# A change to a kernel

A Trainium2 kernel in raw Bass. Each change is traced through the code before it is run; then its result is given, and at the end why.

## The inputs

From the reference program:

~~~python
D_MODEL = 1024
BATCH = 1
SEQ = 256
DEPTH = 1
GLA_HEADS = 4
GLA_DK = 128
GLA_DV = 256
GLA_RANK = 16
GLA_TAU = 16.0
GLA_CHUNK = 64
GLA_QK = GLA_HEADS * GLA_DK
GLA_V = GLA_HEADS * GLA_DV
SGU_GROUPS = 8
SGU_CH = D_MODEL // SGU_GROUPS
SGU_W = SGU_GROUPS * SGU_CH
SGU_CHUNK = 128
PEER_HEADS = 8
PEER_NKEYS = 128
PEER_NEXP = PEER_NKEYS * PEER_NKEYS
PEER_DQ = 256
PEER_TOPK = 16
PEER_BLOCK = 128
EPS = 1e-6
IN_SIZES = (GLA_QK, GLA_QK, GLA_V, GLA_V, GLA_RANK, SGU_W, SGU_W, D_MODEL, D_MODEL)
IN_WIDTH = sum(IN_SIZES)
IN_SPLITS = [int(s) for s in np.cumsum(IN_SIZES)[:-1]]
DEPTH_2 = 2
GRID_W = 64
CTX_LEN = 256
ROPE_THETA = 10000.0
Q_BLOCK = 128
MLA_HEADS = 4
MLA_Q_RANK = 256
MLA_KV_RANK = 128
MLA_NOPE = 64
MLA_ROPE = 32
MLA_V = 64
DIFF_HEADS = 4
DIFF_QK = 32
DIFF_V = 2 * DIFF_QK
GQA_HEADS = 8
GQA_KV_HEADS = 2
GQA_DIM = 64
GQA_GROUP = GQA_HEADS // GQA_KV_HEADS
MIX_WIDTH = MLA_HEADS * MLA_V + DIFF_HEADS * DIFF_V + GQA_HEADS * GQA_DIM
def setup_inputs(seed=0):
    out = dict(first_inputs(seed))
    for name, value in second_inputs(seed + 1).items():
        if name != "x":
            out[name + "_2"] = value
    return out
def setup_inputs(seed=0):
    import zlib
    import numpy as np
    out = dict(_drawn_inputs(seed))
    spreads = {}
    factors = {'b_ada': 4.124,
     'norm1_w': 8.0,
     'w_alpha_up': 2.741,
     'b_alpha': 8.0,
     'gla_norm_w': 8.0,
     'sgu_ln_w': 8.0,
     'sgu_ln_b': 8.0,
     'sgu_b': 8.0,
     'norm2_w': 8.0,
     'peer_w_q': 8.0,
     'peer_keys1': 8.0,
     'peer_keys2': 8.0,
     'peer_down': 8.0,
     'peer_up': 8.0,
     'final_norm_w': 2.899,
     'g_attn_pre_2': 2.919,
     'g_mla_q_2': 8.0,
     'g_mla_kv_2': 6.572,
     'lambda_q2_2': 4.18,
     'lambda_k2_2': 7.059,
     'g_diff_sub_2': 24.616,
     'g_gqa_q_2': 8.0,
     'g_gqa_k_2': 8.0,
     'g_ffn_post_2': 2.893,
     'g_attn_post_2': 4.615,
     'lambda_q1_2': 8.0,
     'lambda_k1_2': 8.0}
    for name, (base, spread) in spreads.items():
        noise = np.random.default_rng([zlib.crc32(name.encode()), seed]).standard_normal(out[name].shape)
        drawn = base * np.exp(spread * noise) if base else spread * noise
        out[name] = __import__('jax').numpy.asarray(drawn.astype(out[name].dtype))
    for name, factor in factors.items():
        out[name] = (out[name] * factor).astype(out[name].dtype)
    return out
~~~

## The kernel

This version passes the check below. Parts that the changes do not touch are left out, as marked.

~~~python
from contextlib import ExitStack
import numpy as np
import concourse.bass as bass
from concourse import mybir
ALU = mybir.AluOpType
ACT = mybir.ActivationFunctionType
AX = mybir.AxisListType
F32 = mybir.dt.float32
F32R = mybir.dt.float32r
U32 = mybir.dt.uint32
P = 128
EPS = 1e-6
# ... lines 13 to 19 left out
NF = 22
LAG = 2
# ... lines 22 to 71 left out
STAGE = {
    "sil": "mod", "ada": "mod", "adt": "mod", "mods": "mod", "A1": "mod", "A2": "mod",
    "norm_a": "norm", "norm_b": "norm", "nT": "norm",
# ... lines 75 to 79 left out
    "pick": "topk", "selT": "topk",
    "oh": "gate", "g": "gate", "pe": "early", "pl": "peer", "pm": "peer", "pd": "peer", "pu": "peer", "peer_out": "peer",
}
def chunk_keys(step):
    kind, a = step[0], step[1:]
    halves = lambda *k, n=1024: [k + ((c * n, (c + 1) * n),) for c in range(2)]
    if kind == "ada":
# ... lines 87 to 95 left out
    if kind == "pd" or (kind == "pe" and a[1] == 0):
        return [("peer", a[0], (0, 1024))]
    if kind == "pu":
        return [("peer", a[0], (1024, 2048))]
# ... lines 100 to 106 left out
    if kind == "fy":
        return [("ffd", a[0], a[2], (0, 1024))]
    return []
def ada_steps(m, groups):
    out, before = [], None
    for g in groups:
        for c in range(4):
            out.append(("ada", m, g, c))
            if c == 0 and before is not None:
                out.append(("adt", m, before))
        before = g
    return out + [("adt", m, before)]
def qkv_steps(l, s, full):
    t = (l, s, "a")
    out = [("nT", t, i, k) for i in range(2) for k in range(2)]
    out += [("pj", l, s, 7)] + [("pj", l, s, 0)] * full + [("scl", l, s, "k")] + [("scl", l, s, "q")] * full
    out += [("pj", l, s, j) for j in ((4, 5, 6) if full else (6,))]
    out += [("lr1", l, s, "k"), ("lr2", l, s, "k", 0), ("lr2", l, s, "k", 1), ("kpe", l, s), ("gn", l, s)]
    out += [("tr", l, s, "ka", i) for i in range(2)] + [("pj", l, s, 3)]
    if full:
        out += [("lr1", l, s, "q"), ("lr2", l, s, "q", 0), ("lr2", l, s, "q", 1), ("qpe", l, s)]
    out += [("tr", l, s, n, i) for n in (("kk", "pg", "qa") if full else ("kk",)) for i in range(2)]
    out += [("pj", l, s, j) for j in ((1, 2) if full else (2,))]
    return out + [("rd", l, s)] + [("tr", l, s, "pd", i) for i in range(2)]
def make_units():
    out = [(1, h, i, u) for h in range(4) for i in range(2) for u in range(2)]
    return out + [(k, h, i, 1) for k, heads in ((0, 4), (2, 8)) for h in range(heads) for i in range(2)]
UNITS = make_units()
def head_of(n):
    return UNITS[n][1] + {1: 0, 0: 4, 2: 8}[UNITS[n][0]]
def attend_steps(l, s):
    out = []
    for n in range(48):
        out += [("as", l, s, n)] * (n < 40) + [("nm", l, s, n - 2)] * (2 <= n < 42)
        if 4 <= n < 44 and UNITS[n - 4][3]:
            out.append(("at", l, s, n - 4))
        if 6 <= n < 46 and UNITS[n - 6][2:] == (1, 1):
            out.append(("av", l, s, head_of(n - 6)))
        if 8 <= n < 48 and UNITS[n - 8][2:] == (1, 1) and UNITS[n - 8][0] != 1 and UNITS[n - 8][1] % 2:
            out.append(("ao", l, s, head_of(n - 8) // 2 - 2))
        out += [("df_a", l, s)] * (n == 24) + [("df_b", l, s)] * (n == 27) + [("dT", l, s)] * (n == 30)
    return out
def out_steps(l, s):
    return ([("gB", l, s, "a", h) for h in range(2)] + [("op", l, s, j) for j in range(4)] +
            [("an_a", l, s, "a"), ("an_b", l, s, "a")])
def pre_steps(l, s):
    t = (l, s, "f")
    out = [("norm_k", t), ("norm_b", t)] + [("nT", t, i, k) for i in range(2) for k in range(2)]
    return out + [("gB", l, s, "f", h) for h in range(2)]
def ffn_steps(l, s):
    out = []
    for j in range(NF + LAG):
        out += [("fh", l, s, j, n) for n in range(2)] * (j < NF) + [("fs", l, s, j)] * (j < NF)
        out += [("fy", l, s, j - LAG)] * (j >= LAG)
# ... lines 161 to 167 stand in the diff
    ta, tb = sum(ca), sum(cb)
    out, i, j, da, db = [], 0, 0, 0.0, 0.0
    while i < len(a) or j < len(b):
        if j == len(b) or (i < len(a) and da / ta <= db / tb):
            out.append(a[i])
            da += ca[i]
            i += 1
        else:
            out.append(b[j])
            db += cb[j]
            j += 1
    return out
# ... lines 180 to 186 stand in the diff
    mix = []
    for j in range(4):
        mix += [("v", j), ("decay", j)]
    mix += [("sv", 0), ("decay", 4), ("sv", 1), ("decay", 5), ("sv", 2), ("sv", 3)]
    mix += [("ktT", i) for i in range(2)] + [("su", 0), ("ln", 0)] + [("AT", i) for i in range(2)]
    mix += [("S", 0, 0), ("S", 0, 1), ("su", 1), ("ln", 1), ("S", 1, 0), ("S", 1, 1), ("su", 2), ("ln", 2)]
    mix += [("S", 2, 0), ("S", 2, 1), ("su", 3), ("ln", 3)]
    mix += [("o", i, j) for i in range(2) for j in range(2)] + [("on",), ("r", 0)]
    mix += [("sgu", i, j) for i in range(2) for j in range(2)]
    mix += [("r", j) for j in range(1, 4)] + [("ga", j) for j in range(4)] + [("gb", j) for j in range(4)]
    n = 0
    for k, step in enumerate(mix):
        plan.append(step)
        if step[0] in ("v", "sv", "su", "r", "ga", "gb"):
            n += 2
            while fill and n > 0:
                plan.append(fill.pop(0))
                n -= 1
    plan += fill + [("merge", 0), ("merge", 1)] + [("gB1", h) for h in range(2)]
    plan += [("mT", i, h) for i in range(2) for h in range(2)] + [("wout", j) for j in range(4)]
    def take(k):
        got, late[:] = late[:k], late[k:]
        return got
    early = [("pe", j, q) for j in range(NA) for q in range(4)]
    def soon(k, parts=4):
        got, early[:] = early[:k * parts], early[k * parts:]
        return got
    plan += [("top_in",), ("norm_a", "h2"), ("norm_b", "h2")]
    plan += [("nT", "h2", i, k) for i in range(2) for k in range(2)]
    for h in range(8):
        plan += [("wq", h)] + [("t16", h - 1, 0)] * (h > 0) + soon(1, 2) + [("t16", h - 1, 1)] * (h > 0) + soon(1, 2)
        plan += [("sc", h)]
    plan += soon(1) + [("t16", 7, 0)] + soon(1) + [("t16", 7, 1), ("IF",)]
    for i in range(2):
        plan += [("cand", i)] + soon(2)
        for q in range(4):
            plan += [("top2", i, q)] + soon(3 if q < 3 else 2)
        for q, tiles in enumerate((2, 2, 2, 2, 1, 1)):
            plan += [("pick", i, q)] + soon(tiles)
        plan += [("selT", i)]
    rest, n = len(early), 0
    plan += [("oh", 0), ("oh", 1), ("oh", 2)]
    for t in range(128):
        plan += [("g", t)] + [("oh", t + 3)] * (t + 3 < 128)
        while n < rest and (n + 1) * 128 <= (t + 1) * rest:
            plan += soon(1, 1)
            n += 1
    plan += [("pl", j) for j in range(2)] + take(4)
# ... lines 235 to 241 stand in the diff
    ctx += qkv_steps(0, 1, True)
# ... lines 243 to 249 stand in the diff
    plan += [("norm_k", (1, 0, "a")), ("norm_b", (1, 0, "a"))] + qkv_steps(1, 0, True) + attend_steps(1, 0)
    return plan + out_steps(1, 0) + pre_steps(1, 0) + ffn_steps(1, 0) + [("done",)]
PLAN = make_plan()
ORDER, CHUNKS = [], {}
for _step in PLAN:
    _keys = chunk_keys(_step)
    CHUNKS[_step] = list(range(len(ORDER), len(ORDER) + len(_keys)))
    ORDER += _keys
def program(nc, dram, out_d, xs_d, as_d, T):
    with ExitStack() as st:
        T.begin(nc, st)
        def sb(name, words, dt=F32, where=st):
            return where.enter_context(nc.sbuf_tensor(name, [P, words], dt))
        def v2(ap, a):
            return ap.rearrange("p (a b) -> p a b", a=a)
        RAW = sb("RAW", NRAW * 1024)
        SPL = sb("SPL", NSPL * 2048, F32R)
        HH, HL = sb("HH", 2048, F32R), sb("HL", 2048, F32R)
        WHL = sb("WHL", 3 * 512, F32R)
        CS = sb("CS", 48, F32R)
        cols, cons = sb("cols", NCOL), sb("cons", NCON)
        MOD, AB, ST = sb("MOD", 240), sb("AB", 176), sb("ST", 320)
        TMP = sb("TMP", 2816)
        R = sb("R", 28672)
        early = ExitStack()
        EXT = sb("EXT", 4096, where=early)
        early.close()
        HCH, HCL = sb("HCH", 2048, F32R), sb("HCL", 2048, F32R)
        bk = [st.enter_context(nc.psum_tensor(f"bk{i}", [P, 512], F32)) for i in range(8)]
        H = ((v2(HH[:, :], 8), v2(HL[:, :], 8)), (v2(HCH[:, :], 8), v2(HCL[:, :], 8)))
        col = {n: cols[:, o:o + w] for n, (o, w) in COLS.items()}
        con = {n: cons[:, o:o + w] for n, (o, w) in CONS.items()}
        ident, iota = con["ident"], con["iota"]
        def source(key):
            a = dram[key[0]]
            for k in key[1:-1]:
                a = a[k]
            lo, hi = key[-1]
# ... lines 288 to 297 left out
        def ps(*key):
            return bk[T.bank.get(key, 0)][:, :]
# ... lines 300 to 306 left out
        MODS = {("ada",): (CS[:, 0:16], 1, col["b_ada"], MOD[:, 0:48]),
                ("ada2", 0): (CS[:, 16:48], 2, col["b_ada2a"], MOD[:, 48:144]),
                ("ada2", 1): (CS[:, 16:48], 2, col["b_ada2b"], MOD[:, 144:240])}
# ... lines 310 to 314 left out
        mods = {}
        for l in range(2):
            for s in range(2):
                m = MOD[:, 48 + 96 * l + 48 * s:96 + 96 * l + 48 * s]
                n = 16 * (2 + 4 * l + 2 * s)
                mods[(l, s)] = dict(m=m, A=AB[:, n:n + 8], ga=AB[:, n + 8:n + 16], FA=AB[:, n + 16:n + 24],
# ... lines 321 to 354 left out
        for i in range(2):
            t = dict(cand=room(2048), tv=room(128), tp=room(128).bitcast(U32), gt=room(128))
            t["side"] = [dict(pu=room(128).bitcast(U32), pf=room(128), res=room(128), oh=room(2048)) for _ in range(2)]
# ... lines 358 to 422 left out
        def turned_after(l, s, n):
            if n == "pd":
                return T.at("pd", l, s) if s == 0 else T.at("out", ("pj", l, s, 2))
            if n == "qa":
                return T.at("qa", l, s) if s == 0 else T.at("out", ("lr2", l, s, "q", 1))
# ... lines 428 to 454 left out
        for l, s in ((0, 0), (0, 1), (1, 0), (1, 1)):
            m, q = mods[(l, s)], QS[(l, s)]
# ... lines 457 to 459 left out
        def ss_of(t):
            s = NORM[t]["s"]
            known = ("norm_k", t) in CHUNKS
            return stat(6 if known else 0, 2, s), stat(2, 2, s), stat(4, 2, s)
        hidden = {}
        for step in PLAN:
            if step[0] in ("pm", "pd", "fs"):
                hidden[step[1:] if step[0] == "fs" else ("peer",) + step[1:]] = len(hidden)
# ... lines 468 to 473 left out
        def hid_act(key):
            n = hidden[key]
            if key[0] == "peer":
# ... lines 477 to 490 left out
        def gpsimd_program(e):
# ... lines 492 to 532 left out
            def c_in():
                pool.wait_ge(T.at("mul", ("peer", 99)), T.at("saved"))
# ... lines 535 to 546 left out
            def scl(l, s, n):
                off = 56 if n == "k" else 62
                power(stat(off + 2, 2, s), stat(off, 2, s), 2, "scl", l, s, n)
# ... lines 550 to 552 left out
            def an_a(l, s, k):
# ... lines 554 to 556 left out
            steps = {"sil": sil, "norm_a": norm, "norm_k": norm, "mix_in": mix_in, "AT": at_, "ln": ln, "on": on,
                     "top_in": top_in, "c_in": c_in, "nT": nT, "scl": scl, "gn": gn,
                     "an_a": an_a, "df_a": df_a}
# ... lines 560 to 564 left out
        def scalar_program(e):
# ... lines 566 to 593 left out
            def ada(m, g, c):
                if c == 3:
                    key = ("ada", m, g)
# ... lines 597 to 602 left out
            def norm_a(t):
# ... lines 604 to 607 left out
            def nT(t, i, k):
# ... lines 609 to 611 left out
                if k == 0:
                    key = ("nT", t, i, 0)
                    act.wait_ge(T.at("full", key), {"h1": T.at("A1"), "h2": T.at("A2")}.get(t) or T.at("mods", t[0]))
# ... lines 615 to 683 left out
            def pick(i, q):
# ... lines 685 to 723 left out
            def pl(j):
                act.wait_ge(T.at("kept", j), T.at("full", ("g", 63)))
                hidden_free(("peer", j))
                e.dma_start(hid_act(("peer", j)), as_d[j]).then_inc(*T.up(f"d_again{j % 3}", 16, [("gelu", j)]))
            def pm(j):
                hidden_hi(("peer", j))
            def pd(j):
                key = ("peer", j)
                act.wait_ge(T.at("full", ("pd", j)))
                hidden_free(key)
                A(hid_act(key), ps("pd", j)[:, 0:256], ACT.Gelu, ("out", ("pd", j)), ("gelu", j))
                hidden_hi(key)
            def gB2_(h):
                act.wait_ge(T.at("mul", ("peer", 99)))
                spread(("gB2", h), gB2[:, h * 512:(h + 1) * 512])
            def lam():
# ... lines 740 to 762 left out
            def scl(l, s, n):
# ... lines 764 to 767 left out
            def lr1(l, s, n):
# ... lines 769 to 772 left out
                if n == "q":
                    act.wait_ge(T.at("full", ("lr2", l, s, "k", 1)))
                for k in range(kc):
                    A(aT3[:, k, :], ps(*key)[:, k * 256:(k + 1) * 256], ACT.Identity, ("out", key), scale=gcol[:, k:k + 1])
            def lr2(l, s, n, i):
                if n == "q":
                    key = ("lr2", l, s, n, i)
# ... lines 780 to 816 left out
            def an_a(l, s, k):
                q = QS[(l, s)]
                if k == "f":
                    act.wait_ge(T.at("out", ("fy", l, s, 2)))
                squares(v2(q["oY"], 2), stat(8, 2, s), q["junk"][:, 0:1024], ("an_s", l, s, k))
            def an_b(l, s, k):
# ... lines 823 to 832 left out
            def fo(l, s):
                for i in range(2):
                    key = ("fy", l, s, 2 * i + 1)
                    act.wait_ge(T.at("full", ("fy", l, s)))
                    A(v2(QS[(l, s)]["oY"], 2)[:, i, 512:1024], ps(*key), ACT.Copy, ("out", key))
            steps = {"sil": sil_, "ada": ada, "norm_a": norm_a, "nT": nT, "qk": qk, "decay": decay,
                     "v": project("v", vt, ACT.Copy), "sv": project("sv", sv, ACT.Gelu), "su": project("su", su, ACT.Gelu),
                     "r": gate_("r", ACT.Silu), "ga": gate_("ga", ACT.Sigmoid), "gb": gate_("gb", ACT.Sigmoid),
                     "ktT": ktT_, "AT": at_, "ln": ln, "o": o_, "gB1": gB1_, "mT": mT, "wq": wq, "sc": sc, "pick": pick,
                     "selT": selT, "g": g, "pe": pe_, "pl": pl, "pm": pm, "pd": pd, "gB2": gB2_, "lam": lam, "pj": pj, "scl": scl, "lr1": lr1,
                     "lr2": lr2, "tr": tr_, "as": as_, "at": at, "ao": ao, "dT": dT, "gB": gB, "op": op, "an_a": an_a,
                     "an_b": an_b, "fs": fs, "fo": fo}
# ... lines 845 to 854 left out
        def vector_program(e):
# ... lines 856 to 944 left out
            def mods_(l):
                dve.wait_ge(dve.own)
                for s in range(2):
                    m = mods[(l, s)]
# ... lines 949 to 951 left out
                    tt(m["gf"], m["m"][:, 40:48], col[f"fpost{l}"], ALU.mult, ("mods", l))
            def norm_a(t):
                dve.wait_ge(T.at("ss", t))
                mean_eps(ss_of(t)[0], D, "norm", t)
            def norm_k(t):
# ... lines 957 to 959 left out
            def norm_b(t):
# ... lines 961 to 968 left out
            def nT(t, i, k):
# ... lines 970 to 974 left out
                dve.wait_ge(T.at("full", key), {"h1": T.at("A1"), "h2": T.at("A2")}.get(t) or T.at("mods", t[0]))
# ... lines 976 to 1112 left out
            def pick(i, q):
                t, s = TOP[i], q % 2
                d, gt3, sm = t["side"][s], v2(t["gt"], 8), stat(40 + 8 * i, 8)
                oh = d["oh"].rearrange("p (n a) -> p n a", a=16)
                dve.wait_ge(dve.own)
                if q < 2:
                    if s == 0:
                        ts(d["pu"], t["tp"], 4, None, ALU.logical_shift_right, None)
                    else:
                        ts(d["pu"], t["tp"], 15, None, ALU.bitwise_and, None)
                    dve.wait_ge(dve.own)
                    cp(d["pf"], d["pu"])
                    dve.wait_ge(dve.own)
                    tt(oh, d["pf"].unsqueeze(2).to_broadcast([P, 128, 16]),
                       iota[:, 0:16].unsqueeze(1).to_broadcast([P, 128, 16]), ALU.is_equal)
                    if s == 0:
                        tv3 = v2(t["tv"], 8)
                        tt(gt3, tv3, tv3[:, :, 0:1].to_broadcast([P, 8, 16]), ALU.subtract, ("gt0", i))
                elif q < 4:
                    oh4 = d["oh"].rearrange("p (h k a) -> p h k a", h=8, k=16)
                    tt(oh4, oh4, I5f[:, i, s, :, :].unsqueeze(2).to_broadcast([P, 8, 16, 16]), ALU.mult)
                elif q == 4:
                    rsum(d["res"], oh, ALU.add)
                    dve.wait_ge(T.at("gt1", i))
                    rsum(sm, gt3, ALU.add)
                    dve.wait_ge(dve.own)
                    e.reciprocal(sm, sm).then_inc(*dve.up())
                    dve.wait_ge(dve.own)
                    tt(gt3, gt3, sm.unsqueeze(2).to_broadcast([P, 8, 16]), ALU.mult)
                else:
                    rsum(d["res"], oh, ALU.add, ("pick", i))
            def oh_(n):
                dve.wait_ge(T.at("selT", 0), T.at("selT", 1))
                if n >= 3:
                    dve.wait_ge(T.at("ohs", n - 3))
                for m in range(2):
                    s, t = (n % 3) * 512 + m * P, slice(2 * n + m, 2 * n + m + 1)
                    ts(TMP[:, s:s + P], iota, i1T[:, t], gateT[:, t], ALU.is_equal, ALU.mult)
                    ts(TMP[:, s + 256:s + 256 + P], iota, i2T[:, t], None, ALU.is_equal, None, ("one", n))
            def hidden_lo(key):
                hi, lo = hid(key)
                dve.wait_ge(T.at("hh", key))
                tt(lo, hid_act(key), hi.bitcast(F32), ALU.subtract, ("hl", key))
            def pd(j):
                key = ("peer", j)
# ... lines 1158 to 1164 stand in the diff
                dve.wait_ge(T.at("srow"))
                for l in range(2):
                    r = srow[:, 320 * l + 192:320 * l + 320].rearrange("p (a b c) -> p a b c", a=2, b=2)
                    pr = v2(lamp[:, 64 * l:64 * l + 64], 2)
                    tt(pr, r[:, :, 0, :], r[:, :, 1, :], ALU.mult)
                    dve.wait_ge(dve.own)
                    rsum(stat(16 + 4 * l, 2, 1), pr, ALU.add, ("lam0", l))
                for l in range(2):
                    e2, lm, g = stat(18 + 4 * l, 2, 1), lamc[:, l:l + 1], srow[:, 320 * l:320 * l + 64]
                    dve.wait_ge(T.at("lam1", l))
                    tt(lm, e2[:, 1:2], e2[:, 0:1], ALU.subtract)
                    dve.wait_ge(dve.own)
                    ts(lm, lm, LAM_INIT[l], None, ALU.subtract, None)
                    ts(g, g, 1.0 - LAM_INIT[l], None, ALU.mult, None, ("lam",))
            def peer_out():
                for c in range(4):
                    i, h = c // 2, c % 2
                    s, key = slice(h * 512, (h + 1) * 512), ("py", c)
                    dve.wait_ge(T.at("full", ("py",)), T.at("gB2", h), T.at("x3"), dve.own)
                    tt(yb[:, s], ps(*key), gB2[:, s], ALU.mult, ("out", key))
                    dve.wait_ge(dve.own)
                    tt(LX[0][:, i, s], LX[0][:, i, s], yb[:, s], ALU.add, ("x2", c))
            def scl(l, s, n):
                kc, src3 = low(l, s, n)[:2]
                w, off = kc * P, 56 if n == "k" else 62
                a, r, y = stat(off, 2, s), stat(off + 2, 2, s), stat(off + 4, 2, s)
                dve.wait_ge(T.at("sq", l, s, n))
                mean_eps(a, w, "scl", l, s, n)
                newton(r, y, a, "scl", l, s, n)
                for i in range(2):
                    dst = QS[(l, s)]["aT"][:, 512 + i * w:512 + (i + 1) * w] if n == "k" else src3[:, i, :]
                    ts(dst, src3[:, i, :], r[:, i:i + 1], None, ALU.mult, None, ("scl", l, s, n))
            def lr2(l, s, n, i):
                if n == "k":
                    key, q = ("lr2", l, s, n, i), QS[(l, s)]
                    kvp = ps(*key).rearrange("p (h d) -> p h d", h=4)
                    dve.wait_ge(T.at("full", key))
                    cp(q["KA4"][:, i, :, 0:64], kvp[:, :, 0:64])
                    cp(q["VV3"][:, i, 0:256].rearrange("p (h d) -> p h d", h=4), kvp[:, :, 64:128], ("out", key))
# ... lines 1204 to 1236 left out
            def qpe(l, s):
                if s == 0:
                    dve.wait_ge(T.at("out", ("lr2", l, s, "q", 1)))
                    rope(QS[(l, s)]["KA4"][:, :, :, 64:96], con["cosS"], con["sinS"], 4, 16, DS[s], ("qa", l, s))
            def rd(l, s):
                if s == 0:
                    dve.wait_ge(T.at("out", ("pj", l, s, 2)))
                    rope(QS[(l, s)]["PD3"].rearrange("p i (n d) -> p i n d", d=32), con["cosS"], con["sinS"], 16, 16,
                         DS[s], ("pd", l, s))
# ... lines 1246 to 1253 left out
            def nm(l, s, n):
# ... lines 1255 to 1258 left out
                if kind == 1 and u == 1:
                    dve.wait_ge(dve.own, T.at("lam"))
# ... lines 1261 to 1268 left out
                dve.wait_ge(T.at("turned", *key))
                tt(H[s][1][:, block_of(p), :], ps(*key)[:, 0:256], H[s][0][:, block_of(p), :].bitcast(F32), ALU.subtract,
                   ("out", key))
            def df_a(l, s):
                key, d, sq, sd = ("avd", l, s), QS[(l, s)]["Yd"], DS[s][:, 0:512], stat(136, 8, s)
                dve.wait_ge(T.at("full", key))
                cp(d, v2(ps(*key), 2), ("out", key))
                dve.wait_ge(dve.own)
                tt(v2(sq, 2), d, d, ALU.mult)
                dve.wait_ge(dve.own)
                rsum(sd, sq.rearrange("p (n d) -> p n d", d=64), ALU.add)
                dve.wait_ge(dve.own)
                mean_eps(sd, 64, "diff", l, s)
            def df_b(l, s):
                d = QS[(l, s)]["Yd"].rearrange("p i (h d) -> p (i h) d", d=64)
                sd, r, y = stat(136, 8, s), stat(144, 8, s), stat(152, 8, s)
                newton(r, y, sd, "diff", l, s)
                tt(d, d, r.unsqueeze(2).to_broadcast([P, 8, 64]), ALU.mult)
                dve.wait_ge(dve.own)
                tt(d, d, srow[:, 320 * l:320 * l + 64].unsqueeze(1).to_broadcast([P, 8, 64]), ALU.mult, ("yd", l, s))
            def dT(l, s):
                key = ("dT", l, s)
                dve.wait_ge(T.at("turned", *key))
                tt(H[s][1][:, 2:4, :], v2(ps(*key), 2), H[s][0][:, 2:4, :].bitcast(F32), ALU.subtract, ("out", key))
            def an_a(l, s, k):
                dve.wait_ge(T.at("an_s", l, s, k))
                mean_eps(stat(8, 2, s), D, "an", l, s, k)
            def an_b(l, s, k):
                q, a, r, y = QS[(l, s)], stat(8, 2, s), stat(10, 2, s), stat(12, 2, s)
                newton(r, y, a, "an", l, s, k)
                dve.wait_ge(T.at("gB", l, s, k, 1))
                for i in range(2):
                    yi = v2(q["oY"], 2)[:, i, :]
                    stt(yi, yi, r[:, i:i + 1], q["gB"], ALU.mult, ALU.mult)
                    dve.wait_ge(dve.own)
                    tt(LX[s][:, i, :], LX[s][:, i, :], yi, ALU.add, ("x3" if i else "x3a", l, s, k))
            def fs(l, s, j):
                key = (l, s, j)
# ... lines 1307 to 1313 stand in the diff
                    dve.wait_ge(T.at("full", ("fy", l, s)))
                    cp(v2(QS[(l, s)]["oY"], 2)[:, i, 0:512], ps(*key), ("out", key))
            steps = {"sil": sil_, "adt": adt, "A1": a1, "A2": a2, "mods": mods_, "norm_a": norm_a, "norm_k": norm_k,
# ... lines 1317 to 1323 stand in the diff
            for step in PLAN:
                if step[0] != "pe":
                    ahead = max([ahead] + [n + LEAD + 1 for n in CHUNKS[step]])
                elif step[2] == 2:
                    ahead = CHUNKS[("pe", step[1], 0)][0] + LEAD + 1
                while done < min(ahead, len(ORDER)):
                    split_lo(done)
                    done += 1
                dve.stage = STAGE.get(step[0], "layer")
                if step[0] in steps:
                    steps[step[0]](*step[1:])
        @block.tensor
        def tensor_program(e):
            pe = Engine(e, "pe", T)
            held, turn = {}, {}
            def take(key, rotation):
                n = turn.get(rotation, 0)
                turn[rotation] = n + 1
                b = rotation[n % len(rotation)]
                if b in held:
                    pe.wait_ge(T.at("out", held[b]))
                held[b], T.bank[key] = key, b
                return bk[b][:, :]
            def mm(out, lhsT, rhs, start, stop, *points):
                ins = e.matmul(out, lhsT, rhs, start=start, stop=stop, skip_group_check=True)
                if points:
                    ins.then_inc(*pe.up(*points))
            def blocks(b, srcs, rows, *points):
                for n, a in enumerate(srcs):
                    ins = e.transpose(b[0:rows, n * P:(n + 1) * P], a, ident)
                    if n == len(srcs) - 1:
                        ins.then_inc(*pe.up(*points))
            def tok(key, b, Hs, n):
                chunks = CHUNKS[key]
                for c, m in enumerate(chunks):
                    hi, lo = split(m)
                    pe.wait_ge(T.at("hi", m), T.at("lo", m))
                    w = (v2(hi, 4), v2(lo, 4))
                    for i in range(2):
                        for k in range(4):
                            hs = [h[:, 4 * c + k, i * P:(i + 1) * P] for h in Hs]
                            for q, (x, y) in enumerate(pairs(hs, [v[:, k, :] for v in w])):
                                last = i == 1 and k == 3 and q == 2
                                done = [("used", m)] + [("full", key)] * (c == 1)
                                mm(b[:, i * n:(i + 1) * n], x, y, c == 0 and i == 0 and k == 0 and q == 0,
                                   c == 1 and k == 3 and q == 2, *(done if last else ()))
            def feat(m, out, Hs, *points, ks=range(8)):
                hi, lo = split(m)
                pe.wait_ge(T.at("hi", m), T.at("lo", m))
                w = (v2(hi, 8), v2(lo, 8))
                for k in ks:
                    for q, (x, y) in enumerate(pairs([v[:, k, :] for v in w], [h[:, k, :] for h in Hs])):
                        last = k == 7 and q == 2
                        mm(out, x, y, k == 0 and q == 0, last, *((("used", m),) + points if last else ()))
            def spread(key, gcol, rotation):
                b = take(key, rotation)
                for k in range(4):
                    c = 4 * key[-1] + k
                    mm(b[:, k * P:(k + 1) * P], gcol[:, c:c + 1].to_broadcast([P, P]), ident, True, True,
                       *((("full", key),) if k == 3 else ()))
            def columns(key, src, rotation):
                b = take(key, rotation)
                k0 = 4 * key[-1]
                blocks(b, [src[:, (k0 + k) * P:(k0 + k + 1) * P] for k in range(4)], P, ("full", key))
            MIX, MODB, GATE, EARLY = (0, 1, 2, 3, 4, 5), (6, 7), (2, 3, 4, 5), (6, 7)
            PROJ = {(0, 1): (6, 7), (0, 0): (5, 6, 7), (1, 0): (5, 6, 7), (1, 1): (5, 6, 7)}
            SCORE = {(0, 1): (0, 1, 2), (0, 0): (0, 1, 2, 3, 4, 5), (1, 0): (0, 1, 2, 3, 4, 5)}
            VALUE = {(0, 1): (3, 4), (0, 0): (6, 7), (1, 0): (6, 7)}
            REST = {(0, 1): (0, 1, 2), (0, 0): (5, 6, 7), (1, 0): (5, 6, 7)}
            def ada(m, g, c):
                cs, ns = MODS[m][:2]
                M, key = 2 * ns, ("ada", m, g)
                n = CHUNKS[("ada", m, g, c)][0]
                b = take(key, MODB) if c == 0 else ps(*key)
                pe.wait_ge(T.at("cs"), T.at("hi", n), T.at("lo", n))
                for k in range(2):
                    x = cs[:, (2 * c + k) * M:(2 * c + k + 1) * M]
                    for q, y in enumerate(split(n)):
                        last = k == 1 and q == 1
                        done = [("used", n)] + [("full", key)] * (c == 3)
                        mm(b[0:M, :], x, y[:, k * 512:(k + 1) * 512], c == 0 and k == 0 and q == 0, c == 3 and last,
                           *(done if last else ()))
            def adt(m, g):
                ns, key = MODS[m][1], ("adt", m, g)
                M, r = 2 * ns, row(m, g)
                b = take(key, MODB)
                pe.wait_ge(T.at("row", m, g), T.at("cons"))
                for n in range(4):
                    mm(b[:, n * ns:(n + 1) * ns], r[0:M, n * P:(n + 1) * P], con["sel"][0:M, 0:ns], True, True,
                       *((("full", key),) if n == 3 else ()))
            def nT(t, i, k):
                pe.wait_ge(T.at("xn", t, i), T.at("cons"))
                if t in ("h1", "h2"):
                    rotation = MIX
                else:
                    rotation = (PROJ if t[2] == "a" else REST)[t[:2]]
                columns(("nT", t, i, k), v2(NORM[t]["xn"], 2)[:, i, :], rotation)
            def alr():
                b = take(("alr",), MIX)
                pe.wait_ge(T.at("walr"), T.at("hT", "h1", 1))
                for k in range(8):
                    mm(b[0:16, 0:256], v2(walr, 8)[:, k, :], v2(ht, 8)[:, k, :], k == 0, k == 7,
                       *((("full", ("alr",)),) if k == 7 else ()))
            def qk(j):
                b = take(("qk", j), MIX)
                for n, m in enumerate(CHUNKS[("qk", j)]):
                    feat(m, b[:, n * 256:(n + 1) * 256], H[0], *((("full", ("qk", j)),) if n == 1 else ()))
            def z_():
                pe.wait_ge(T.at("wau"), T.at("out", ("alr",)))
                for j in range(2):
                    b = take(("z", j), MIX)
                    for i in range(2):
                        h = 2 * j + i
                        mm(b[:, i * 256:i * 256 + 256], wau[0:16, h * P:(h + 1) * P], alrT[0:16, :], True, True,
                           *((("full", ("z", j)),) if i == 1 else ()))
            def project(kind):
                def run(j):
                    key = (kind, j)
                    tok(key, take(key, MIX), H[0], 256)
                return run
            def ktT_(i):
                b = take(("ktT", i), MIX)
                pe.wait_ge(T.at("kt"))
                blocks(b, [kt[:, h * 256 + i * P:h * 256 + (i + 1) * P] for h in range(4)], P, ("full", ("ktT", i)))
            def at_(i):
                b = take(("AT", i), MIX)
                pe.wait_ge(T.at("qd"))
                for h in range(4):
# ... lines 1452 to 1454 left out
            def S_(c, j):
                b = take(("S", c, j), MIX)
# ... lines 1457 to 1462 left out
            def o_(i, j):
                key = ("o", i, j)
                b = take(key, MIX)
# ... lines 1466 to 1476 left out
            def sgu(i, j):
                key = ("sgu", i, j)
                b = take(key, MIX)
# ... lines 1480 to 1484 left out
            def gB1_(h):
                pe.wait_ge(T.at("A2"))
                spread(("gB1", h), MOD[:, 16:24], MIX)
            def mT(i, k):
                pe.wait_ge(T.at("m", i))
                columns(("mT", i, k), v2(o, 2)[:, i, :], MIX)
            def wout(j):
                pe.wait_ge(T.at("out", ("mT", 1, 1)))
                tok(("wout", j), take(("wout", j), MIX), H[0], 256)
            def wq(h):
                b = take(("wq", h), MIX)
# ... lines 1496 to 1498 left out
            def sc(h):
                key, q = ("sc", h), qh[h % 2]
                b = take(key, MIX)
# ... lines 1502 to 1506 left out
            def selT(i):
                key, t = ("selT", i), TOP[i]
                b = take(key, MIX)
                pe.wait_ge(T.at("pick", i))
                blocks(b, [t["gt"], t["side"][0]["res"], t["side"][1]["res"]], P, ("full", key))
            def g(n):
                key = ("g", n // 2)
                b = ps(*key) if n % 2 else take(key, GATE)
# ... lines 1515 to 1521 left out
            def second_product(key, m, banks, first, last, *points):
                hi, lo = split(m)
                pe.wait_ge(T.at("hh", key), T.at("hl", key), T.at("hi", m), T.at("lo", m))
                for i in range(2):
                    for h in range(2):
                        xs = [x[:, i * P:(i + 1) * P] for x in hid(key)]
                        ys = [y[:, h * 512:(h + 1) * 512] for y in (hi, lo)]
                        for q, (x, y) in enumerate(pairs(xs, ys)):
                            end = i == 1 and h == 1 and q == 2
                            mm(banks[2 * i + h], x, y, first and q == 0, last and q == 2,
                               *((("used", m), ("second", key)) + points if end else ()))
            def pe_(j, q):
                b = take(("pe", j), EARLY) if q == 0 else ps("pe", j)
                feat(CHUNKS[("pe", j, 0)][0], b[:, 0:256], H[0], ("full", ("pe", j)), ks=range(2 * q, 2 * q + 2))
            def pd(j):
                b = take(("pd", j), (4, 5))
                feat(CHUNKS[("pd", j)][0], b[:, 0:256], H[0], ("full", ("pd", j)))
            def pu(j):
                if j == 0:
                    for c in range(4):
                        take(("py", c), (c,))
                second_product(("peer", j), CHUNKS[("pu", j)][0], [ps("py", c) for c in range(4)], j == 0, j == P - 1,
                               *((("full", ("py",)),) if j == P - 1 else ()))
# ... lines 1545 to 1547 left out
            def pj(l, s, j):
                key = ("pj", l, s, j)
                b = take(key, PROJ[(l, s)])
                pe.wait_ge(T.at("hT", (l, s, "a"), 1))
                tok(key, b, H[s], 160 if j == 7 else 256)
            def lr1(l, s, n):
                kc, src3 = low(l, s, n)[:2]
                key, w = ("lr1", l, s, n), kc * P
                b = take(key, PROJ[(l, s)])
                pe.wait_ge(T.at("scl", l, s, n))
# ... lines 1558 to 1563 left out
            def lr2(l, s, n, i):
                kc, _, _, wb, w = low(l, s, n)
                key = ("lr2", l, s, n, i)
                aT3 = v2(QS[(l, s)]["aT"][:, 0:kc * 256], kc)
                b = take(key, PROJ[(l, s)])
# ... lines 1569 to 1572 left out
            def tr_(l, s, n, i):
                key = ("tr", l, s, n, i)
                srcs, rows, _ = turned(l, s, n, i)
                b = take(key, PROJ[(l, s)])
                pe.wait_ge(turned_after(l, s, n))
                blocks(b, srcs, rows, ("full", key))
            def as_(l, s, n):
                key, (qa, ks) = ("as", l, s, n), score_in(l, s, n)
                b = take(key, SCORE[(l, s)])
                if n == 0:
                    for k in (0, 1)[s:]:
                        pe.wait_ge(*[T.at("out", ("tr", l, k, t, 1)) for t in ("ka", "kk", "pd")])
                    pe.wait_ge(*[T.at("out", ("tr", l, s, t, 1)) for t in ("pg", "qa", "pd")])
                for m, k in enumerate(ks):
                    mm(b[:, m * 256:(m + 1) * 256], qa, k, True, True, *((("full", key),) if m == len(ks) - 1 else ()))
            def at(l, s, n):
                key = ("at", l, s, n)
                b = take(key, SCORE[(l, s)])
                pe.wait_ge(T.at("nm", l, s, n))
                blocks(b, [QS[(l, s)]["PR"][n % 6][:, k * P:(k + 1) * P] for k in range(2 if s else 4)], P, ("full", key))
            def av(l, s, g):
                vals, pt, last = value_in(l, s, g), weights_t(l, s, g), 1 if s else 3
                if g == 0:
                    for k in (0, 1)[s:]:
                        pe.wait_ge(T.at("out", ("lr2", l, k, "k", 1)), T.at("out", ("pj", l, k, 6)),
# ... lines 1598 to 1600 left out
                if g < 4:
                    key = ("avd", l, s)
                    b = take(key, VALUE[(l, s)]) if g == 0 else ps(*key)
                    for i in range(2):
                        for k, v in enumerate(vals):
                            end = i == 1 and k == last
                            done = [("pv", l, s, g)] + [("full", key)] * (g == 3)
                            mm(b[:, i * 256 + 64 * g:i * 256 + 64 * g + 64], pt[:, k, i * P:(i + 1) * P], v, k == 0,
                               k == last, *(done if end else ()))
                    return
                key = ("av", l, s, g // 2 - 2)
                b = ps(*key) if g % 2 else take(key, VALUE[(l, s)])
                r = slice(64 * (g % 2), 64 * (g % 2) + 64)
                for k, v in enumerate(vals):
                    done = [("pv", l, s, g)] + [("full", key)] * (g % 2)
                    mm(b[r, 0:256], v, pt[:, k, :], k == 0, k == last, *(done if k == last else ()))
            def dT(l, s):
                key, d = ("dT", l, s), QS[(l, s)]["Yd"]
                b = take(key, SCORE[(l, s)])
                pe.wait_ge(T.at("yd", l, s))
                blocks(b, [d[:, i, k * P:(k + 1) * P] for k in range(2) for i in range(2)], P, ("full", key))
            def gB(l, s, k, h):
                pe.wait_ge(T.at("mods", l))
                spread(("gB", l, s, k, h), mods[(l, s)]["ga" if k == "a" else "gf"], REST[(l, s)])
            def op(l, s, j):
                b = take(("op", l, s, j), REST[(l, s)])
                pe.wait_ge(T.at("out", ("dT", l, s)), T.at("out", ("av", l, s, 5)))
                tok(("op", l, s, j), b, H[s], 256)
            def fh(l, s, j, n):
                key = ("fs", l, s, j)
                b = take(key, (4,)) if n == 0 else ps(*key)
# ... lines 1632 to 1634 left out
            def fy(l, s, j):
                if j == 0:
                    for c in range(4):
                        take(("fy", l, s, c), (c,))
                second_product((l, s, j), CHUNKS[("fy", l, s, j)][0], [ps("fy", l, s, c) for c in range(4)], j == 0,
                               j == NF - 1, *((("full", ("fy", l, s)),) if j == NF - 1 else ()))
            steps = {"ada": ada, "adt": adt, "nT": nT, "alr": alr, "qk": qk, "z": z_, "ktT": ktT_, "AT": at_, "S": S_,
                     "o": o_, "sgu": sgu, "gB1": gB1_, "mT": mT, "wout": wout, "wq": wq, "sc": sc, "selT": selT, "g": g,
                     "pe": pe_, "pd": pd, "pu": pu, "gB2": gB2_, "pj": pj, "lr1": lr1, "lr2": lr2, "tr": tr_, "as": as_, "at": at,
                     "av": av, "dT": dT, "gB": gB, "op": op, "fh": fh, "fy": fy}
# ... lines 1645 to 1668 left out
def kernel(**inputs):
# ... lines 1670 to 1695 left out
    ffn = np.concatenate([a["w_ffn_gate_2"].reshape(2, D, NF, 1, P), a["w_ffn_up_2"].reshape(2, D, NF, 1, P)],
                         axis=3).reshape(2, D, NF * 256)
    arrays = {
# ... lines 1699 to 1701 left out
        "ada": tiles(a["w_ada"][0], 512),
        "ada2": np.stack([tiles(a["w_ada_2"][l], 512) for l in range(2)]),
# ... lines 1704 to 1711 left out
        "peer": np.concatenate([e, u], axis=2),
# ... lines 1713 to 1720 left out
        "ffd": a["w_ffn_down_2"].reshape(2, NF, P, D),
# ... lines 1722 to 1738 left out
~~~

## The check

Each version is built for the chip and then run in the instruction-level simulator with its race detector on. The run must end, and the outputs must be finite and agree with the reference within bounds. A version can fail by a data race, a semaphore race, a deadlock, NaN or inf, wrong values, a read of memory that it has not written, or a refusal by the build. The simulator fills memory that was never written with NaN and refuses most reads of bytes that still belong to an earlier tile.

## Change 1, to the kernel above

~~~diff
--- before.py
+++ after.py
@@ -161,7 +161,7 @@
     return out + [("fo", l, s), ("an_a", l, s, "f"), ("an_b", l, s, "f")]
 COST = {"nT": 0.5, "pj": 5.8, "lr1": 0.6, "lr2": 1.0, "tr": 0.6, "as": 1.0, "at": 0.5, "av": 1.5,
         "gB": 0.6, "op": 5.8, "fh": 2.9, "fy": 2.8, "pd": 2.9, "pu": 2.8, "scl": 0.5, "gn": 2.0, "rd": 1.0,
-        "norm_a": 3.0, "norm_b": 4.0, "norm_k": 3.0, "an_a": 3.0, "an_b": 4.0, "peer_out": 3.0}
+        "norm_a": 3.0, "norm_b": 4.0, "norm_k": 3.0, "an_a": 3.0, "an_b": 4.0, "peer_out": 3.0, "ada": 0.9}
 def weave(a, b):
     cost = lambda steps: [COST.get(s[0], 0.3) for s in steps]
     ca, cb = cost(a), cost(b)
@@ -180,7 +180,7 @@
 def make_plan():
     first, l0, l1 = ("ada",), ("ada2", 0), ("ada2", 1)
     fill = ada_steps(first, range(4, 12)) + [("A2",)]
-    late = ada_steps(l0, range(12)) + [("mods", 0)] + ada_steps(l1, range(12)) + [("mods", 1)]
+    late, last = ada_steps(l0, range(12)) + [("mods", 0)], ada_steps(l1, range(12)) + [("mods", 1)]
     plan = [("sil",), ("norm_a", "h1"), ("norm_b", "h1")] + ada_steps(first, range(4)) + [("A1",), ("mix_in",)]
     plan += [("nT", "h1", i, k) for i in range(2) for k in range(2)] + [("alr",)]
     plan += [("qk", j) for j in range(4)] + [("z",)]
@@ -235,7 +235,7 @@
     peer = []
     for j in range(P + LAG):
         peer += [("pl", j + 2)] * (j + 2 < NA) + [("pm", j)] * (j < NA) + [("pd", j)] * (NA <= j < P)
-        peer += [("pu", j - LAG)] * (j >= LAG) + take(2 if j % 8 < 2 else 1)
+        peer += [("pu", j - LAG)] * (j >= LAG) + take(j % 3 > 0)
     cut = peer.index(("pd", 100))
     assert not late
     ctx = [("c_in",), ("gB2", 0), ("gB2", 1), ("lam",), ("norm_a", (0, 1, "a")), ("norm_b", (0, 1, "a"))]
@@ -243,7 +243,8 @@
     plan += peer[:cut] + weave(peer[cut:], ctx)
     chain = [("peer_out",), ("norm_a", "fin"), ("norm_b", "fin"), ("norm_a", (0, 0, "a")), ("norm_b", (0, 0, "a"))]
     plan += weave(chain + qkv_steps(0, 0, True), attend_steps(0, 1)) + attend_steps(0, 0)
-    plan += weave(out_steps(0, 0) + pre_steps(0, 0), out_steps(0, 1) + pre_steps(0, 1) + ffn_steps(0, 1))
+    side = weave(out_steps(0, 1) + pre_steps(0, 1) + ffn_steps(0, 1), last)
+    plan += weave(out_steps(0, 0) + pre_steps(0, 0), side)
     kv1 = [("norm_k", (1, 1, "a")), ("norm_b", (1, 1, "a"))] + qkv_steps(1, 1, False)
     ffn = ffn_steps(0, 0)
     plan += ffn[:24] + weave(ffn[24:], kv1)
@@ -1158,7 +1159,11 @@
                 a = hid_act(key)
                 dve.wait_ge(T.at("gelu", j), T.at("G", 63))
                 tt(a, a, gate(j), ALU.mult, ("mul", key))
-                hidden_lo(key)
+                if j < LAG:
+                    hidden_lo(key)
+            def pu(j):
+                if j + LAG < P:
+                    hidden_lo(("peer", j + LAG))
             def pm(j):
                 pd(j)
             def lam():
@@ -1307,7 +1312,11 @@
                 a = hid_act(key)
                 dve.wait_ge(T.at("silu", *key))
                 tt(a, a, ps("fs", *key)[:, 256:512], ALU.mult, ("mul", key), ("out", ("fs",) + key))
-                hidden_lo(key)
+                if j < LAG:
+                    hidden_lo(key)
+            def fy(l, s, j):
+                if j + LAG < NF:
+                    hidden_lo((l, s, j + LAG))
             def fo(l, s):
                 for i in range(2):
                     key = ("fy", l, s, 2 * i)
@@ -1317,7 +1326,7 @@
                      "norm_b": norm_b, "nT": nT, "alr": alr, "z": z_, "decay": decay, "S": S_, "ln": ln, "o": o_,
                      "on": on, "sgu": sgu, "r": gate_("r", o), "ga": gate_("ga", o), "gb": gate_("gb", su),
                      "merge": merge, "mT": mT, "wout": wout, "t16": t16, "IF": if_, "cand": cand, "top2": top2,
-                     "pick": pick, "oh": oh_, "pm": pm, "pd": pd, "lam": lam, "peer_out": peer_out, "scl": scl, "lr2": lr2,
+                     "pick": pick, "oh": oh_, "pm": pm, "pd": pd, "pu": pu, "fy": fy, "lam": lam, "peer_out": peer_out, "scl": scl, "lr2": lr2,
                      "kpe": kpe, "gn": gn, "qpe": qpe, "rd": rd, "as": as_, "nm": nm, "ao": ao, "df_a": df_a, "df_b": df_b, "dT": dT,
                      "an_a": an_a, "an_b": an_b, "fs": fs, "fo": fo}
             ahead = done = 0
~~~

### Trace

1. Hunks in order.
 - COST: `"ada": 0.9` added; affects only the `weave` orders.
 - `make_plan`: `late` keeps the layer-0 `ada2` steps and `("mods", 0)`; layer 1 moves to `last`.
 - Peer loop: `take(j % 3 > 0)` replaces takes of 1 or 2.
 - After attention: `last` is woven with the (0,1) output and FFN steps into `side`, then with the (0,0) output and pre steps. PE banks: MODB = (6, 7), REST[(0, 1)] = (0, 1, 2), REST[(0, 0)] = (5, 6, 7), FFN banks 0 to 4.
 - DVE `pd`: `hidden_lo` stays only for j < LAG; new `pu` does it for j + LAG.
 - DVE `fs` and new `fy`: the same for FFN hidden tiles.
 - Steps table: `pu` and `fy` registered for DVE.

2. Does `assert not late` hold? `late` has 12*4 `ada` + 12 `adt` + 1 = 61 steps. The printed `take(4)` removes 4. In j = 0..129 there are 44 multiples of 3, so 86 single takes; 90 exceeds 61. A bool slices as 0 or 1. The assertion closes.

3. Is `("mods", 0)` planned before its readers in ctx? It is the 57th loop take. Complete triples give 56 by j = 83, j = 84 gives none, j = 85 gives the 57th. The cut is at `("pd", 100)`, so ctx comes later. Closed.

4. Is `hidden_lo` planned before its PE consumer? For the peer, iteration j holds pd(j) or pm(j), then pu(j-2). DVE does `lo` for tiles 0 and 1 at once; at pu(0) it does tile 2, whose multiply was in pd(2), just before. At pu(50) it does tile 52, and at pu(125) tile 127; pu(126) and pu(127) do none. PE `second_product` for tile 2 runs in pu(2), later. It waits `T.at("hl", key)`. Every tile is covered once.

5. For the FFN, fy(0) follows fs(2), so DVE `lo` for tile 2 follows its `mul`; fy(19) covers tile 21, and fy(20), fy(21) do none. `hidden_lo` waits `T.at("hh", key)`, signalled by ACT. The slot function `hid` is left out, so its reuse distance is not judged; in plan order the new `lo` is only a step or so later and still before its product.

6. Now the woven `last`. PE `ada` does `b = take(key, MODB) if c == 0 else ps(*key)`, and the point `("full", key)` is attached only when c == 3. ACT evacuates at `if c == 3`. So from c = 0 to c = 3 the bank stays in `held` with an "out" that cannot come until PE reaches c = 3. `take` does `if b in held: pe.wait_ge(T.at("out", held[b]))`. Can another step take that bank in between? REST[(0, 0)] contains 6 and 7, and `gB`, `op` and `nT` of (0,0) use it.

7. Costs for the inner weave. A = out(0,1) 31.4 + pre 10.2 + ffn 203.1 = 244.7. `last` = 48*0.9 + 12*0.3 + 0.3 = 47.1. Inner order begins gB, ada(g0,c0), gB, op, c1, op, c2, op, c3, op, then ada(g1,c0), adt(g0). Cumulative side cost: 0.6, 1.5, 2.1, 7.9, 8.8, 14.6, 15.5, 21.3, 22.2.

8. Outer weave: ta = 41.6, tb = 291.8.
 - gB(0,0,h0) first, fraction 0.0144, so side runs to cost 4.21 or above: gB, ada(g0,c0), gB, op (7.9, 0.0271).
 - gB(0,0,h1): fraction 0.0288. Side: ada c1 (8.8, 0.0302).
 - op(0,0,0): fraction 0.168. Side then runs through c2 and c3 of group 0.
 So gB h1 and op 0 both take from (5, 6, 7) while group 0 is open.

9. Which banks? Printed earlier uses of tuple (5, 6, 7) are `qkv_steps(0, 0, True)`: 4 nT, 7 pj + 1 more (j = 7, 0, 4, 5, 6, 3, 1, 2, thus 8 in all), 2 lr1, 4 lr2, and tr 2 + 6 + 2 = 10. Total 28. Hence gB h0: 28 mod 3 = 1, bank 6; gB h1 bank 7; op 0 bank 5; op 1 bank 6; op 2 bank 7; op 3 bank 5. The `gB2_` rotation is left out; bank 5 belongs to `pd` then, and its count is assumed not to be in this tuple.

10. The `(6, 7)` parity depends on NA and `gB2_`, both left out, so both parities are followed. Call group 0's bank X. Takes run ada0: X, ada1: other, adt0: X, ada2: other, adt1: X, so every later group is on the other bank.

11. X = 7: gB(0,0,h1) takes bank 7 between c0 and c1. PE waits for "out" of `("ada", ("ada2", 1), 0)`. That needs ACT after "full", which needs c = 3 on the same PE stream behind the wait. A cycle.

12. X = 6: groups from 1 on sit in bank 7. Does op 2 (bank 7) fall inside one? Before op 2 the outer da is 1.2 + 11.6 = 12.8, threshold 12.8/41.6*291.8 = 89.8. In A, the pre steps end at 41.6; FFN j = 0, 1 add 6.1 each (53.8), j = 2, 3 add 8.9 each (71.6), then fh 74.5, fh 77.4. In `last`, group 3's c2 ends at 14.4. It is placed at A = 71.6, since 13.5/47.1*244.7 = 70.1; c3 needs A above 74.8, so it waits for 77.4. Side cost is 88.9 after the first fh and 91.8 after the second, which passes 89.8. op 2 therefore enters between c2 and c3 of group 3, whose bank 7 is held. PE waits on its own later matmul again.

13. Could a queue reorder free it? The Trainium skill's TensorE page lets only LDWEIGHTS be pulled ahead and keeps matmuls in program order; a semaphore wait in the sequencer stream holds all that follows. The cycle stands on either parity. Before the change, the layer-1 groups ran in the peer phase, whose planned banks were 0 to 5, so this overlap is new.

14. Is a different (5, 6, 7) phase an escape? With groups open almost continuously and twelve takes from the tuple, each of 6 and 7 is requested four times, so escape would be unlikely even then.

15. Weighing. The count, mods order and delayed `hidden_lo` close on printed lines. The certain fault is the open `ada` accumulation bank in (6, 7) requested by REST[(0, 0)] takes: PE waits for an evacuation that depends on its own later matmul. The forecast is a deadlock, at gB h1 or at op 2 of (0, 0) at the latest.

Verdict before the run: it deadlocks (chance of passing: 4 in 100).

### Result

The version deadlocked.

~~~text
DeadlockException: Deadlock detected!
simulate(): machine quiescent with 41 timeline(s) still parked — deadlock:
  core 0 I-10819: parked on SemWait { wait: SyncWait { sync_type: semaphore, id: 104, ant_name: Some("act_ring"), wait_mode: sem_ge_imm, wait_value: Some(470), wait_reg: None }, receive_overhead_ns: 7 }
  core 0 I-1464: parked on SemWait { wait: SyncWait { sync_type: semaphore, id: 104, ant_name: Some("act_ring"), wait_mode: sem_ge_imm, wait_value: Some(470), wait_reg: None }, receive_overhead_ns: 0 }
  core 0 I-23147: parked on SemWait { wait: SyncWait { sync_type: semaphore, id: 142, ant_name: Some("act_mod"), wait_mode: sem_ge_imm, wait_value: Some(26), wait_reg: None }, receive_overhead_ns: 29 }
[cut]
~~~

## Trying a fix

Step 11 found it: `act_mod` 26, I-23147's wait, is likely layer 1's group-0 evacuation, waited for by `gB` behind bank 7; `act_ring` 470, I-10819's and I-1464's, likely follows. The message is cut. Moving `REST[(0, 0)]` off `MODB` also mends step 12's bank, without reordering.

~~~diff
--- before.py
+++ after.py
@@ -1399,5 +1399,5 @@
             SCORE = {(0, 1): (0, 1, 2), (0, 0): (0, 1, 2, 3, 4, 5), (1, 0): (0, 1, 2, 3, 4, 5)}
             VALUE = {(0, 1): (3, 4), (0, 0): (6, 7), (1, 0): (6, 7)}
-            REST = {(0, 1): (0, 1, 2), (0, 0): (5, 6, 7), (1, 0): (5, 6, 7)}
+            REST = {(0, 1): (0, 1, 2), (0, 0): (5,), (1, 0): (5, 6, 7)}
             def ada(m, g, c):
                 cs, ns = MODS[m][:2]
~~~

In the woven phase the (0, 0) side then takes only bank 5, the (0, 1) side banks 0 to 4 and `ada` and `adt` banks 6 and 7, so no take can meet an open group. Each bank 5 user finishes in its own plan step and is evacuated there. The risk is `row` and the other left-out buffers: their new lifetime beside the FFN may hide a race. The bank fault itself looks closed. Chance of passing: 70 in 100.

The patched version passed the check.

The pass bears out the bank fault and the patch cures it; the row and buffer race feared in the forecast did not show. Not run on a chip. Given up is the three-bank rotation of the (0, 0) `gB`, `op` and `nT` steps after attention: each now waits for bank 5's last evacuation. The readings of the two semaphore counts, and the evacuation of bank 5 within each plan step, rest on left-out lines. No run tested the moved `hidden_lo` alone.

## Why change 1 failed

A bank opened in one plan step and signalled full in a later one must not be requested in between: `take` puts its wait ahead of the matmuls that would release it. The rule comes from the code. Before the change, layer-1 groups ended before `("pd", 100)`, where only `ada` and `adt` took from (6, 7), alternating.

A chip would hang too (not run): by the Trainium skill's TensorE page, the engine pulls only LDWEIGHTS ahead and keeps matmuls in program order.

The trace in hindsight. The forecast of a deadlock was right. Step 6 decided it, by asking whether a step can take the bank between c0 and c3; steps 8 and 9 placed `gB` h1 on bank 7 there. Recounted, the 28 earlier takes, the side costs 7.9 and 8.8, and 88.9 and 91.8 around the threshold 89.8 hold. Step 9 rested on a left-out line, the rotation of `gB2_`; step 10 met the left-out `NA` by following both parities. The message likely points to step 11's parity; step 12's branch would wait for group 3, three groups later. The deadlock alone does not settle the new `hidden_lo` placement of steps 4 and 5, but the patched version keeps those lines unchanged and passed.

To carry over. When steps that hold a PSUM bank open across several plan steps are woven with others, check that no `take` returns that bank between the first matmul and the one that signals full. A `take` from a shared rotation that returns another bank is safe there if that bank is not itself held open, as `adt` shows.
